# A change to a kernel

A Trainium2 kernel in raw Bass. Each change is traced through the code before it is run; then its result is given, and at the end why.

## The inputs

From the reference program:

~~~python
D_MODEL = 1024
BATCH = 1
SEQ = 128
DEPTH = 2
DEC_BATCH = 1
DEC_SEQ = 512
PAST_LEN = 128
GRID_W = 64
N_EVEN = (DEPTH + 1) // 2
N_ODD = DEPTH // 2
EPS = 1e-6
Q_BLOCK = 128
ROPE_BASE = 10000.0
B_HEADS = 8
B_KV_HEADS = 2
B_HEAD_DIM = 64
A_HEADS = 4
A_QK_DIM = 64
A_V_DIM = 128
A_CHUNK = 64
EVEN_IN = B_HEADS * B_HEAD_DIM + 2 * B_KV_HEADS * B_HEAD_DIM + A_HEADS * (2 * A_QK_DIM + 2 * A_V_DIM) + 4 * A_HEADS
EVEN_MIX = B_HEADS * B_HEAD_DIM + A_HEADS * A_V_DIM
C_HEADS = 8
C_Q_LORA = 384
C_KV_LORA = 256
C_NOPE = 64
C_ROPE = 32
C_V = 64
D_RNN = 512
RG_BLOCKS = 8
RG_BW = D_RNN // RG_BLOCKS
RG_C = 8.0
CONV_W = 4
CONV_LEFT = 2
ODD_IN = C_Q_LORA + C_KV_LORA + C_ROPE + 2 * D_RNN
ODD_MIX = C_HEADS * C_V + D_RNN
N_EXPERTS = 16
EXPERT_FF = 512
EC_CAPACITY = 2
kernel_name = 'hybrid_diffusion_prefix_step'
~~~

The reference program's inputs, by name, type and shape:

~~~text
x_prompt: float32 [1, 128, 1024]
x_sample: float32 [1, 512, 1024]
state_mlstm_C: float32 [1, 1, 2, 4, 64, 128]
state_mlstm_n: float32 [1, 1, 2, 4, 64]
state_mlstm_m: float32 [1, 1, 2, 4]
cache_gqa_k: float32 [1, 1, 128, 2, 64]
cache_gqa_v: float32 [1, 1, 128, 2, 64]
cache_mla_ckv: float32 [1, 1, 128, 256]
cache_mla_krope: float32 [1, 1, 128, 32]
state_rglru_h: float32 [1, 1, 2, 512]
c: float32 [1, 1024]
c_ctx: float32 [1024]
norm1_w: float32 [2, 1024]
norm2_w: float32 [2, 1024]
final_norm_w: float32 [1024]
ada_w: float32 [2, 1024, 6144]
ada_b: float32 [2, 6144]
ev_w_in: float32 [1, 1024, 2320]
ev_w_out: float32 [1, 1024, 1024]
gqa_q_norm: float32 [1, 64]
gqa_k_norm: float32 [1, 64]
mlstm_gate_b: float32 [1, 16]
mlstm_norm_w: float32 [1, 512]
od_w_in: float32 [1, 1024, 1696]
od_w_out: float32 [1, 1024, 1024]
mla_q_norm: float32 [1, 384]
mla_kv_norm: float32 [1, 256]
mla_w_uq: float32 [1, 384, 768]
mla_w_ukv: float32 [1, 256, 1024]
rg_conv_w: float32 [1, 4, 512]
rg_conv_b: float32 [1, 512]
rg_wa: float32 [1, 2, 8, 64, 64]
rg_ba: float32 [1, 2, 512]
rg_wx: float32 [1, 2, 8, 64, 64]
rg_bx: float32 [1, 2, 512]
rg_lambda: float32 [1, 2, 512]
router_w: float32 [2, 1024, 16]
exp_w_gate: float32 [2, 16, 1024, 512]
exp_w_up: float32 [2, 16, 1024, 512]
exp_w_down: float32 [2, 16, 512, 1024]
~~~

## The kernel

This version passes the check below. Parts that the changes do not touch are left out, as marked.

~~~python
import itertools
import math
from contextlib import ExitStack
import concourse.bass as bass
from concourse import mybir
F32 = mybir.dt.float32
F32R = mybir.dt.float32r
U32 = mybir.dt.uint32
I32 = mybir.dt.int32
BF16 = mybir.dt.bfloat16
ALU = mybir.AluOpType
ACT = mybir.ActivationFunctionType
AX = mybir.AxisListType
P = 128
D = 1024
KD = D // P
NS, NP = 512, 128
NT = NS + NP
TILES = NT // P
ST = NS // P
# ... lines 21 to 32 left out
CH, CQL, CKVL, CNOPE, CROPE, CV = 8, 384, 256, 64, 32, 64
# ... lines 34 to 38 left out
CAPS, CAPP = NS * 2 // NE, NP * 2 // NE
CAP = CAPS + CAPP
FB = FF // P
class Steps:
    def __init__(self, eng, sem):
        self.eng, self.sem, self.n = eng, sem, 0
    def __call__(self, ins):
        self.n += 1
        ins.then_inc(self.sem, 1)
        return self.n
    def wait(self):
        self.eng.wait_ge(self.sem, self.n)
# ... lines 51 to 54 left out
    def __init__(self, ap, at=0):
        self.ap, self.at = ap, at
# ... lines 57 to 68 left out
def build(nc, A, O):
    ctx = ExitStack()
    with ctx:
# ... lines 72 to 79 left out
        def sem(name):
            in_use.append(nc.alloc_semaphore(name))
            return in_use[-1]
# ... lines 83 to 93 left out
        xT = sb("xT", [P, KD, NT])
        xr = sb("xr", [P, TILES, D])
        proj = sb("proj", [P, TILES, PROJ_W])
        ident = sb("ident", [P, P])
        small = sb("small", [P, 640])
        hold = sb("hold", [P, 2, D])
        psum = ctx.enter_context(nc.psum_tensor("psum", [P, 8, 512], F32))
        def bank(n, w=512):
            return psum[:, n, 0:w]
# ... lines 103 to 117 left out
        xm = sb("xm", [P, 2, D])
# ... lines 119 to 128 left out
        def load_bias(sp, c, loaded):
            l, j = CHUNKS[c]
            for g in range(GRP):
                at = j * 2048 + g * 512
                sp.dma_start(modrow[32 * g:32 * g + 2, c % 2, :], A["ada_b"][l:l + 1, at:at + 512].to_broadcast([2, 512])).then_inc(loaded, 16)
# ... lines 134 to 144 left out
        NCUT = len(FRONT_CUTS)
# ... lines 146 to 175 left out
        onehot_dh, onehot_step, onehot_dt, pick_raw, spread = (gtab[:, a:b] for a, b in ((0, 8), (8, 13), (13, 23), (23, 75), (75, 127)))
# ... lines 177 to 200 left out
        def front():
            s = {n: sem("f0_" + n) for n in ("consts", "cin", "silu", "fixed", "ada", "row_act", "row_dve", "modT", "modcol", "recip", "diag", "tmp", "tmpa", "xhigh",
# ... lines 203 to 206 left out
            s_p = [sem(f"f0_p{i}") for i in range(NMOD)]
            s_ada = [sem(f"f0_ada{k}") for k in range(KD)]
            x_in = [sem(f"f0_x{t}") for t in range(TILES)]
            w_in = [sem(f"f0_w{i}") for i in range(NCUT)]
# ... lines 211 to 219 left out
            N = NCUT * TILES
            weights = [front_weight(i) for i in range(NCUT)]
            by_act = [1 if n // TILES in (0, 4) or n % 2 == 0 else 0 for n in range(N)]
# ... lines 223 to 260 left out
            def heads(x):
                return x.rearrange("p (h d) -> p h d", d=BD)
            with nc.Block("front") as block:
                @block.sync
                def _(sp):
# ... lines 266 to 295 left out
                    sp.dma_start(gate_b, A["mlstm_gate_b"].to_broadcast([P, 16])).then_inc(s["gb"], 16)
# ... lines 297 to 332 left out
                def _(pe):
# ... lines 334 to 378 left out
                    def gate(step):
# ... lines 380 to 389 left out
                        elif step == 3:
                            pe.wait_ge(s["S"], 1)
                            pe.matmul(psum[0:GR, 5, 16:21], spread[0:8, :], S8[0:8, :], start=True, stop=True).then_inc(s["mp"], 1)
# ... lines 393 to 445 left out
                def _(act):
                    own = Steps(act, s["aown"])
                    def root(t):
                        act.wait_ge(x_in[t], 16)
                        act.activation(junk, xr[:, t, :], ACT.Square, accum_out=ssq[:, t:t + 1]).then_inc(s["ssq"], 1)
                        act.wait_ge(s["ssq"], t + 1)
                        act.activation(rstd[:, t:t + 1], ssq[:, t:t + 1], ACT.Sqrt, scale=1.0 / D, bias=EPS).then_inc(s["root"], 1)
# ... lines 453 to 459 left out
                    def evict(n):
# ... lines 461 to 469 left out
                        elif i == 3:
                            act.activation(proj[:, t, C_KA:C_KA + 256], src[:, 0:256], ACT.Copy, scale=AQ ** -0.5).then_inc(s["half"], 1)
# ... lines 472 to 476 left out
                    def gate(step):
# ... lines 478 to 482 left out
                        elif step == 3:
                            act.wait_ge(s["gM"], 2)
                            act.activation(g_w1[0:GR], g_m[0:GR], ACT.Exp, scale=-1.0, bias=mp52[0:GR]).then_inc(s["gE"], 1)
                            act.activation(g_en[0:GR], g_en[0:GR], ACT.Exp, scale=-1.0).then_inc(s["gE"], 1)
# ... lines 487 to 499 left out
                    for what, n in plan:
# ... lines 501 to 507 left out
                        elif what == "apply":
# ... lines 509 to 513 left out
                            for k in range(4, KD):
                                ins = act.activation(xm[:, n % 2, k * P:(k + 1) * P], bank(5 + 2 * (n % 2))[:, (k - 4) * P:(k - 3) * P], ACT.Identity,
                                                     scale=modcol[:, 1, k, c:c + 1], bias=modcol[:, 0, k, c:c + 1])
# ... lines 517 to 519 left out
                            act.activation(xTh[:, :, n * P:(n + 1) * P], xm[:, n % 2, :].rearrange("p (k c) -> p k c", k=KD), ACT.Copy).then_inc(s["xhigh"], 1)
# ... lines 521 to 526 left out
                        elif what == "norm_a":
# ... lines 528 to 533 left out
                            act.activation(hroot[:, 10 * n:10 * n + 10], hsum[:, 10 * n:10 * n + 10], ACT.Sqrt, scale=1.0 / BD, bias=EPS).then_inc(s["hroot"], 1)
# ... lines 535 to 537 left out
                def _(dve):
                    own = Steps(dve, s["own"])
                    mown = Steps(dve, s["mown"])
                    def apply(t):
# ... lines 542 to 549 left out
                        dve.tensor_tensor(xTl[:, t], xm[:, t % 2, :].rearrange("p (k c) -> p k c", k=KD), xTh[:, :, t * P:(t + 1) * P], ALU.subtract).then_inc(s["xlow"], 1)
# ... lines 551 to 616 left out
                            dve.sem_inc(s["S"], 1)
# ... lines 618 to 677 left out
                    for what, n in plan:
# ... lines 679 to 683 left out
                        elif what == "xs":
                            dve.wait_ge(s["root"], n + 1)
                            dve.reciprocal(rstd[:, n:n + 1], rstd[:, n:n + 1]).then_inc(s["recip"], 1)
# ... lines 687 to 700 left out
                        elif what == "norm_a":
                            dve.wait_ge(s["sq"], n + 1)
                            dve.tensor_reduce(hsum[:, 10 * n:10 * n + 10], heads(roped[:, n % 2, :]), AX.X, ALU.add).then_inc(s["hsum"], 1)
# ... lines 704 to 716 left out
                def _(pool):
# ... lines 718 to 724 left out
                    for t in range(ST):
# ... lines 726 to 731 left out
                        for u in range(2):
                            for a in range(2):
                                pool.tensor_tensor(o[:, :, a, u, :], x[:, :, a, 1 - u, :], sn[:, a, u, :].unsqueeze(1).to_broadcast([P, 10, 16]), ALU.mult).then_inc(s["rot"], 1)
# ... lines 735 to 737 left out
        def mlstm():
            s = {n: sem("ml_" + n) for n in ("kw", "upd", "carry", "qw", "qt", "qc", "ow",
# ... lines 740 to 763 left out
            with nc.Block("mlstm") as block:
                @block.gpsimd
                def _(pool):
                    for n, (d, i) in enumerate(steps):
# ... lines 768 to 770 left out
                        pool.tensor_tensor(QW[:, n % 2, :].rearrange("p (h d) -> p h d", d=AQ), proj[:, t, C_QA:C_QA + AH * AQ].rearrange("p (h d) -> p h d", d=AQ),
                                           col(1, d, t, 0, AH).unsqueeze(2).to_broadcast([P, AH, AQ]), ALU.mult).then_inc(s["qw"], 1)
                    for t in range(TILES):
                        pool.tensor_tensor(OA[:, t], OA[:, t], w, ALU.mult).then_inc(s["ow"], 1)
                    halves = Steps(pool, s["halves"])
                    both = (slice(0, 64), slice(64, P))
                    def key_halves(g):
                        own, other = both[g], both[1 - g]
                        halves.link(pool.tensor_copy(k_low[g][own], kT[g][own]))
                        halves(pool.tensor_copy(k_high[g][other], k_low[g][own]))
                        halves.link(pool.tensor_tensor(k_low[g][own], kT[g][own], k_low[g][own], ALU.subtract))
                        halves(pool.tensor_copy(k_high[g][own], kT[g][own]))
                        halves.link(pool.tensor_copy(k_low[g][other], k_low[g][own]))
                    key_halves(0)
                    halves.link(pool.tensor_copy(q_pair[0:64, 0:4], qT[0:64]))
                    halves.link(pool.tensor_tensor(q_pair[64:P, 0:4], qT[0:64], q_pair[0:64, 0:4], ALU.subtract))
                    key_halves(1)
                @block.tensor
                def _(pe):
# ... lines 790 to 807 left out
                    def bounds(i, d):
# ... lines 809 to 811 left out
                        pe.matmul(bank(2 + d).rearrange("p (i n) -> p i n", i=4), identb[:, :], maskb[:, d, :].unsqueeze(1).to_broadcast([P, 4, P]),
                                  start=True, stop=False, skip_group_check=True)
                        for n in range(4):
                            r, j = n // 2, n % 2
                            mm = pe.matmul(psum[:, 2 + d, n * P:(n + 1) * P], pick[0:64 + GR, 32 * d + AH * t + 2 * j + r:32 * d + AH * t + 2 * j + r + 1].to_broadcast([64 + GR, P]), nm_r[0:64 + GR, :],
# ... lines 817 to 856 left out
                    for i, t in enumerate(order):
# ... lines 858 to 878 left out
                def _(act):
# ... lines 880 to 888 left out
                    def forward(i):
                        act.wait_ge(s["dn"], 2 * i + 1)
                        for n in range(4):
                            r, j = n // 2, n % 2
                            h = 2 * j + r
                            cp = act.activation(HA[:, order[i], h * AV:(h + 1) * AV], psum[:, 4 + r, j * 129:j * 129 + AV], ACT.Copy, scale=dn[:, n:n + 1])
                        cp.then_inc(s["fwd"], 1)
                    def squares(i):
# ... lines 897 to 899 left out
                        for h in range(AH):
                            ins = act.activation(sq[:, h * AV:(h + 1) * AV], HA[:, order[i], h * AV:(h + 1) * AV], ACT.Square,
                                                 accum_out=ssq[:, 4 * i + h:4 * i + h + 1])
                        ins.then_inc(s["sq"], 1)
                    for n, (d, i) in enumerate(steps):
# ... lines 905 to 909 left out
                    for i in range(TILES):
                        if i + 1 < TILES:
                            exponent(i + 1, 0)
                        if i == TILES - 1:
                            act.wait_ge(s["sq"], i)
                            act.activation(rs[:, 0:4 * i], ssq[:, 0:4 * i], ACT.Sqrt, scale=1.0 / AV, bias=EPS).then_inc(s["root"], 1)
# ... lines 916 to 920 left out
                    act.activation(rs[:, 4 * TILES - 4:4 * TILES], ssq[:, 4 * TILES - 4:4 * TILES], ACT.Sqrt, scale=1.0 / AV, bias=EPS).then_inc(s["last_root"], 1)
                    for n, t in enumerate(order):
                        act.wait_ge(s["turned"], n + 1)
                        act.activation(xT[:, 4:8, t * P:(t + 1) * P], bank(n % 4).rearrange("p (k c) -> p k c", k=4), ACT.Copy).then_inc(s["copied"], 1)
                @block.vector
                def _(dve):
                    own = Steps(dve, s["own"])
                    def weigh_keys(u):
# ... lines 929 to 932 left out
                        dve.tensor_tensor(KW[:, u % 4], proj[:, t, C_KA:C_KA + AH * AQ].rearrange("p (h d) -> p h d", d=AQ),
                                          col(3, d, t, 0, AH).unsqueeze(2).to_broadcast([P, AH, AQ]), ALU.mult).then_inc(s["kw"], 1)
# ... lines 935 to 953 left out
                    def divisors(i, d):
# ... lines 955 to 964 left out
                        dve.reciprocal(own4, own4).then_inc(s["dn"], 1)
# ... lines 966 to 993 left out
                        divisors(i, 0)
                        weights(i + 1, 0)
                        divisors(i, 1)
                        backward(i)
                        weights(i + 1, 1)
                    divisors(last, 0)
                    dve.wait_ge(s["root"], 1)
                    own.link(dve.reciprocal(rs[:, 0:4 * last], rs[:, 0:4 * last]))
                    dve.wait_ge(s["ow"], TILES)
                    gated(0)
                    divisors(last, 1)
                    backward(last)
                    for n in range(1, last):
                        gated(n)
                    dve.wait_ge(s["last_root"], 1)
                    own.link(dve.reciprocal(rs[:, 4 * last:4 * TILES], rs[:, 4 * last:4 * TILES]))
                    gated(last)
                @block.sync
                def _(sp):
                    sp.wait_ge(s["carry"], len(sums))
                    for d in range(2):
                        for r in range(2):
                            sp.dma_start(O[2][0, 0, d, r::2].rearrange("j d e -> d j e"), carryp[r * 64:r * 64 + 64, d, :, 0:AV]).then_inc(s["h"], 16)
                            with nc.allow_non_contiguous_dma(reason="words"):
                                sp.dma_start(O[3][0, 0, d, r::2].rearrange("j (d e) -> d j e", e=1), carryp[r * 64:r * 64 + 64, d, :, AV:AV + 1]).then_inc(s["h"], 16)
                    with nc.allow_non_contiguous_dma(reason="words"):
# ... lines 1020 to 1031 stand in the diff
            NSL = len(slots)
# ... lines 1033 to 1053 stand in the diff
                    if "sync" in extra:
                        extra["sync"](sp, s["p"])
                @block.tensor
# ... lines 1057 to 1063 stand in the diff
                            pe.wait_ge(s["c1"], wides(u))
# ... lines 1065 to 1070 stand in the diff
                            pe.wait_ge(s["c1"], ST * (2 * pair + 2))
                            if pair >= 1:
                                pe.wait_ge(s["out"], 2 * pair)
                        part = slice(c * 256, (c + 1) * 256)
                        for r in range(2):
                            h = 2 * pair + r
                            if j < TILES:
                                pe.matmul(psum[64 * r:64 * r + 64, 6 + c, 0:256], v_of(h, 0, j), slots[h % NSL][:, j, part], start=(j == 0), stop=(j == TILES - 1))
                            else:
# ... lines 1080 to 1086 stand in the diff
                            if i >= 2:
                                pe.wait_ge(s["p"], i - 1)
                            if "gpsimd" in extra and t == 0 and h >= 4:
                                pe.wait_ge(s["halves"], 2 * (h - 3))
                            parts = k_of(h, t)
                            for a in range(2 if wide[i] else 1):
                                w = slice(a * HALF, (a + 1) * HALF) if wide[i] else slice(0, short + P)
# ... lines 1094 to 1131 stand in the diff
                                dve.wait_ge(s["o"], (h - NSL) // 2 + 1)
                            if wide[u]:
                                dve.tensor_copy(slots[h % NSL][:, 0:3, t * P:(t + 1) * P], psum[:, 4, 0:3 * P].rearrange("p (b c) -> p b c", c=P)).then_inc(s["c0"], 1)
                            else:
# ... lines 1136 to 1168 stand in the diff
                    if "scalar_end" in extra:
                        extra["scalar_end"](act)
                @block.gpsimd
# ... lines 1172 to 1187 stand in the diff
        wv_low = ring_r[:, 0:2 * 4096].rearrange("p (k n) -> p k n", k=KD)
        wv_high = ring_r[:, 2 * 4096:4 * 4096].rearrange("p (k n) -> p k n", k=KD)
        SPLIT_FIRST = ((0, 1, 2), (3, 4, 5, 6))
        def out_splits(l, s):
            def scalar_end(act):
                act.wait_ge(s["w"], 16)
                for k in SPLIT_FIRST[l]:
                    act.activation(wv_high[:, k, :], wv[:, k, :], ACT.Copy).then_inc(s["high"], 1)
            def vector_end(dve):
                for n, k in enumerate(SPLIT_FIRST[l]):
                    dve.wait_ge(s["high"], n + 1)
                    dve.tensor_tensor(wv_low[:, k, :], wv[:, k, :], wv_high[:, k, :], ALU.subtract).then_inc(s["low"], 1)
            return {"scalar_end": scalar_end, "vector_end": vector_end}
        def out_loads(l, w_out, s):
            def issue(sp, scored):
                sp.dma_start(wv, w_out.rearrange("(k p) n -> p k n", p=P)).then_inc(s["w"], 16)
                if l == 0:
                    for cond in range(2):
                        sp.dma_start(hold[:, cond, :], mod_rows[l, cond:cond + 1, 2 * D:3 * D].to_broadcast([P, D])).then_inc(s["gm"], 16)
                for t in range(TILES):
                    if l == 0:
                        sp.wait_ge(scored, TILES * (((t + 1) * D - 1) // NT + 1))
                    if l:
                        src = x_rows[t * P:(t + 1) * P, :]
                    else:
                        src = A["x_sample"][0, t * P:(t + 1) * P, :] if t < ST else A["x_prompt"][0]
                    sp.dma_start(xr[:, t, :], src).then_inc(s["x"], 16)
                if l:
                    for cond in range(2):
                        sp.dma_start(hold[:, cond, :], mod_rows[l, cond:cond + 1, 2 * D:3 * D].to_broadcast([P, D])).then_inc(s["gm"], 16)
# ... lines 1218 to 1223 left out
        PLACE_OF = {w: m for m, w in enumerate(EXPERT_ORDER)}
        assert place["xT"] == place["ring"] + 4 * 6 * 4096 and place["xr"] == place["xT"] + 4 * KD * NT
        assert place["xm"] == place["hold"] + 4 * 2 * D
        PROJ_SLOT = (TILES * PROJ_W - 4096) // 8 * 8
        SLOT_AT = [("ring", 4 * 4096), ("ring", 5 * 4096), ("proj", PROJ_SLOT), ("ring", 3 * 4096), ("ring", 2 * 4096), ("ring", 0), ("ring", 4096),
                   ("xT", 0), ("xT", 4096), ("hold", 0)]
        NSLOT = len(SLOT_AT)
        wraw = [nc.alloc_sbuf_tensor_at(f"wraw{i}", [P, 4096], F32, offset=place[n] + 4 * at) for i, (n, at) in enumerate(SLOT_AT)]
# ... lines 1232 to 1241 left out
        def expert_semaphores(l):
            return [sem(f"x{l}_w{i}") for i in range(NSLOT)]
# ... lines 1244 to 1247 left out
        def out_and_route(l, early, ready, following, x_in, final_w=None):
            s = {n: sem(f"o{l}_{n}") for n in ("mods", "mm", "gx", "x", "sq", "root", "own", "xm", "turned", "copied",
                                              "lg", "mx", "ex", "pt", "pown", "recip", "aff", "affT", "top", "it", "st", "row0", "row1", "stp", "rowp",
                                              "whigh", "wlow", "xhigh", "xlow", "mrow", "rwm", "shifted", "picked", "chosen", "pick")}
            HALF, B0 = NS // 2, 32
# ... lines 1253 to 1272 left out
            table = small[:, 40:44]
            token_of, slot_of = small[:, 48:48 + TILES], small[0:CAPS, 56:57]
            ssq, rstd, mxs, sums = small[:, 0:5], small[:, 8:13], small[:, 16:21], small[:, 24:29]
# ... lines 1276 to 1279 left out
            def logits(pe, t):
                pe.wait_ge(s["copied"], 2 * t + 2)
                dst = lg[0][:, t * NE:(t + 1) * NE] if t < ST else lg[1]
                for k in range(KD):
                    mm = pe.matmul(dst, xT[:, k, t * P:(t + 1) * P], rwm[t // ST][:, k, :], start=(k == 0), stop=(k == KD - 1))
# ... lines 1285 to 1293 left out
            trunk = ((soft_s, lg[0].rearrange("p (h j e) -> p j h e", h=2, j=2), (2, 2),
                      rstd[:, 0:ST].rearrange("p (h j) -> p j h", h=2), mxs[:, 0:ST].rearrange("p (h j) -> p j h", h=2), sums[:, 0:ST].rearrange("p (h j) -> p j h", h=2),
                      shift_v[:, 0:1, :].unsqueeze(1).to_broadcast([P, 2, 2, NE])),
                     (soft_p, lg[1].rearrange("p (t e) -> p t e", e=NE), (1,),
                      rstd[:, PT:TILES], mxs[:, PT:TILES], sums[:, PT:TILES], shift_v[:, 1:2, :]))
            def softmax_start(dve, own, c):
                soft, v, shape, scale, top, _, shift = trunk[c]
# ... lines 1301 to 1304 left out
                own.link(dve.tensor_tensor(soft, v, scale.unsqueeze(1 + len(shape)).to_broadcast(full), ALU.mult))
                own.link(dve.tensor_tensor(soft, soft, shift, ALU.add))
                own.link(dve.tensor_reduce(top, soft, AX.X, ALU.max))
                dve.tensor_tensor(soft, soft, top.unsqueeze(1 + len(shape)).to_broadcast(full), ALU.subtract).then_inc(s["mx"], 1)
            def softmax_end(dve, own, c):
# ... lines 1310 to 1312 left out
                own.link(dve.reciprocal(total, total))
                dve.tensor_tensor(soft, soft, total.unsqueeze(1 + len(shape)).to_broadcast([P, *shape, NE]), ALU.mult).then_inc(s["aff"], 1)
# ... lines 1315 to 1328 left out
            def root(act, t):
                act.wait_ge(s["x"], 2 * (t + 1))
                act.activation(junk, xr[:, t, :], ACT.Square, accum_out=ssq[:, t:t + 1]).then_inc(s["sq"], 1)
                act.wait_ge(s["sq"], t + 1)
                act.activation(rstd[:, t:t + 1], ssq[:, t:t + 1], ACT.Sqrt, scale=1.0 / D, bias=EPS).then_inc(s["root"], 1)
            def exponent(act, c):
                act.wait_ge(s["mx"], c + 1)
# ... lines 1336 to 1347 left out
            spread = bank(6)[:, 256:256 + CAPS + 2 * CAPP]
            def columns(t, a, b):
                return xr[:, t, :].rearrange("p (d k) -> p k d", k=KD)[:, a:b, :]
            def tensor_choice(pe, selected):
                logits(pe, PT)
                pe.wait_ge(s["picked"], 1)
                pe.matmul(spread[:, 0:CAPS], slot_of.to_broadcast([CAPS, P]), ident[0:CAPS, 0:CAPS], start=True, stop=True).then_inc(s["it"], 1)
# ... lines 1355 to 1368 left out
            def tensor_chosen(pe):
                pe.wait_ge(s["top"], 2)
                for e in range(2):
                    at = CAPS + CAPP * e
                    pe.matmul(spread[:, at:at + CAPP], ident[0:NE, e:e + 1].to_broadcast([NE, P]), idxf[0:NE, CAPS:CAP], start=True, stop=True)
                pe.transpose(bank(7)[0:CAP, 0:NE], idxf[0:NE, :], ident[0:NE, 0:NE])
                pe.transpose(bank(7)[0:CAP, NE:2 * NE], vals[0:NE, :], ident[0:NE, 0:NE]).then_inc(s["it"], 1)
            def scalar_prompts(act):
# ... lines 1377 to 1382 left out
                act.activation(xm[:, PT % 2, :], xr[:, PT, :], ACT.Copy, scale=rstd[:, PT:TILES]).then_inc(s["xm"], 1)
                exponent(act, 1)
                act.activation(table[:, 3:4], ident[:, 0:1], ACT.Silu)
                act.wait_ge(s["xm"], TILES)
                act.dma_start(xm_rows[PT * P:(PT + 1) * P, :], xm[:, PT % 2, :]).then_inc(s["rowp"], 16)
            def vector_choice(dve, own):
# ... lines 1389 to 1392 left out
                own.link(dve.tensor_scalar(idxf[0:NE, CAPS:CAP], iu[0:NE, CAPS:CAP], float(NS), None, ALU.add))
                dve.sem_inc(s["top"], 1)
            def vector_chosen(dve):
                dve.wait_ge(s["it"], 4)
                dve.tensor_scalar(pick_p, spread[:, CAPS:CAPS + 2 * CAPP], token_of[:, PT:TILES], rstd[:, PT:TILES], ALU.is_equal, ALU.mult).then_inc(s["pick"], 1)
# ... lines 1398 to 1414 left out
            with nc.Block(f"out_{l}") as block:
                @block.sync
                def _(sp):
# ... lines 1418 to 1435 left out
                    sp.dma_start(shift_v.rearrange("p c e -> p (c e)"), shift_rows[l:l + 1].rearrange("a c e -> a (c e)").to_broadcast([P, 2 * NE])).then_inc(s["mrow"], 16)
                    for t in range(ST):
                        sp.wait_ge(s["x"], 2 * (t + 1))
                        sp.dma_start(x_rows[t * P:(t + 1) * P, :], xr[:, t, :]).then_inc(s["st"], 16)
                        sp.wait_ge(s["xm"], t + 1)
                        sp.dma_start(xm_rows[t * P:(t + 1) * P, :], xm[:, t % 2, :]).then_inc(s[f"row{t % 2}"], 16)
# ... lines 1442 to 1517 left out
                def _(dve):
                    own = Steps(dve, s["own"])
# ... lines 1520 to 1526 left out
                    def norm(t):
# ... lines 1528 to 1531 left out
                        dve.tensor_scalar(xm[:, t % 2, :], xr[:, t, :], rstd[:, t:t + 1], None, ALU.mult).then_inc(s["xm"], 1)
# ... lines 1533 to 1538 left out
                    def merge():
                        dve.wait_ge(s["it"], 2)
                        first, v_first, second, v_second = [bank(6 + n // 2)[0:CAPS, n % 2 * NE:(n % 2 + 1) * NE] for n in range(4)]
                        i_second, v2, take, d = [merged[0:CAPS, n, :] for n in range(4)]
# ... lines 1543 to 1590 left out
                    dve.reciprocal(rstd[:, PT:TILES], rstd[:, PT:TILES]).then_inc(s["recip"], 1)
                    dve.wait_ge(s["recip"], 1)
                    dve.wait_ge(s["it"], 3)
                    for t in range(ST):
                        dve.tensor_scalar(pick[:, t, :], spread[:, 0:CAPS], token_of[:, t:t + 1], rstd[:, t:t + 1], ALU.is_equal, ALU.mult).then_inc(s["pick"], 1)
# ... lines 1596 to 1609 left out
                def _(act):
                    def turn_copy(t):
                        for h in range(2):
# ... lines 1613 to 1615 left out
                            act.activation(xT[:, 4 * h:4 * h + 4, t * P:(t + 1) * P], bank(4 + h).rearrange("p (k c) -> p k c", k=4), ACT.Copy).then_inc(s["copied"], 1)
                    def rows_high(t):
                        if t >= 2:
                            act.wait_ge(s["mm"], 2 * (t - 1))
                        act.activation(xh[:, t % 2], xT[:, :, t * P:(t + 1) * P], ACT.Copy).then_inc(s["xhigh"], 1)
# ... lines 1621 to 1647 left out
        def experts(l, ready, routed, following, x_in, final_w=None):
            s = {n: sem(f"x{l}_{n}") for n in ("g2", "gat0", "gat1", "sel", "selc", "xT", "xk", "xca", "xcd", "hs", "hid", "hT", "hc", "gates",
# ... lines 1650 to 1669 left out
            def sync(sp):
                routed["sync_after"](sp, s["sel"])
                for c in range(2):
                    sp.dma_start(g2s[c * CAPS:(c + 1) * CAPS, :], mod_rows[l, 0:1, 5 * D + c * 512:5 * D + (c + 1) * 512].to_broadcast([CAPS, 512])).then_inc(s["g2"], 16)
                for q in range(4):
                    sp.dma_start(g2p[quad(q, CAPP), :], mod_rows[l, 1:2, 5 * D + q * QP:5 * D + (q + 1) * QP].to_broadcast([CAPP, QP])).then_inc(s["g2"], 16)
# ... lines 1676 to 1683 left out
                sp.dma_start(ids[0:CAP, :], A["token_ids"].to_broadcast([CAP, NT])).then_inc(s["ids"], 16)
                if final_w:
                    sp.dma_start(projf[:, D:2 * D], A["final_norm_w"].rearrange("(a n) -> a n", a=1).to_broadcast([P, D])).then_inc(final_w, 16)
# ... lines 1687 to 1689 left out
            def gpsimd(pool):
                def gather(e):
                    if e >= 3:
                        pool.wait_ge(s["xT"], 2 * e)
# ... lines 1694 to 1713 left out
            def tensor(pe):
                def turn_rows(e, rows):
                    for h in range(2):
                        for k in range(4):
                            mm = pe.transpose(bank(h)[:, k * CAP + rows.start:k * CAP + rows.stop], xg[rows, e % 2, 4 * h + k::KD], ident[rows, rows])
                        mm.then_inc(s["xT"], 1)
# ... lines 1720 to 1733 left out
                def first_hidden():
# ... lines 1735 to 1737 left out
                    mm.then_inc(s["xT"], 2)
# ... lines 1739 to 1741 left out
                    for n, k in enumerate((0, 4, 1, 5, 2, 6, 3, 7)):
# ... lines 1743 to 1752 left out
                        if n == 7:
# ... lines 1754 to 1756 left out
                            mm.then_inc(s["xT"], 2)
# ... lines 1758 to 1766 left out
                def into_hidden(e, h):
# ... lines 1768 to 1775 left out
                    for k in range(4 * h, 4 * h + 4):
                        pair = [wraw[m % NSLOT][:, k * 512:(k + 1) * 512] for m in (gate_at, up_at)]
# ... lines 1778 to 1788 left out
                def down(e):
# ... lines 1790 to 1795 left out
                    for f in range(FB):
                        pair = [wraw[m % NSLOT][:, f * D + c * 512:f * D + (c + 1) * 512] for c in range(2)]
# ... lines 1798 to 1816 left out
            def scalar(act):
                def modulate(e, conds):
                    for k in range(4):
                        for c in conds:
                            lo, hi = ((0, CAPS), (CAPS, CAP))[c]
                            ins = act.activation(xgT[:, e % 2, k, lo:hi], bank(0)[:, k * CAP + lo:k * CAP + hi], ACT.Identity,
                                                 scale=scale_of[:, c, k:k + 1], bias=shift_of[:, c, k:k + 1])
                    ins.then_inc(s["xca"], 1)
                def modulate_picked(k):
                    return act.activation(xgT[:, 0, k, 0:CAPS], bank(0)[:, k % 4 * P + k // 4 * CAPS:k % 4 * P + (k // 4 + 1) * CAPS], ACT.Identity,
                                          scale=scale_of[:, 0, k:k + 1], bias=shift_of[:, 0, k:k + 1])
                def modulate_prompts(k):
                    return act.activation(xgT[:, :, k, CAPS:CAP], bank(0)[:, 16 * k:16 * k + 2 * CAPP].rearrange("p (e n) -> p e n", e=2), ACT.Identity,
                                          scale=scale_of[:, 1, k:k + 1], bias=shift_of[:, 1, k:k + 1])
                def turned_rows(e):
                    act.wait_ge(s["xT"], 2 * e + 3)
# ... lines 1833 to 1851 left out
                act.wait_ge(s["xT"], 2)
# ... lines 1853 to 1857 left out
                act.wait_ge(s["xT"], 4)
# ... lines 1859 to 1877 left out
            def vector(dve, own):
# ... lines 1879 to 1892 left out
                def turned_rows(e):
                    dve.wait_ge(s["xT"], 2 * e + 4)
# ... lines 1895 to 1928 left out
                dve.wait_ge(s["xT"], 2)
# ... lines 1930 to 1933 left out
                dve.wait_ge(s["xT"], 4)
# ... lines 1935 to 1997 left out
        ra, rb = xtc(ST, CH * CROPE), xtc(ST, CH * CROPE)
# ... lines 1999 to 2024 left out
        def odd_ahead():
            s = {n: sem("n1a_" + n) for n in ("rows", "turnrows", "par", "own", "whigh", "w0", "w1", "w2")}
# ... lines 2027 to 2051 left out
            def vector_before(dve):
                own = Steps(dve, s["own"])
# ... lines 2054 to 2056 left out
                for c in range(2):
                    scale = par[:, 2 * KD * c + KD:2 * KD * (c + 1)]
# ... lines 2059 to 2072 left out
        def odd_front(x_in):
            s = {n: sem("n1_" + n) for n in ("zero", "rg", "tabs", "wxg", "ck", "kvw", "wuq", "whigh", "wlow", "diag", "tmpa", "ab", "sel", "add", "sc", "q",
# ... lines 2075 to 2095 left out
            N = len(units)
# ... lines 2097 to 2126 left out
            with nc.Block("odd_front") as block:
# ... lines 2128 to 2160 left out
                def _(pe):
# ... lines 2162 to 2234 left out
                    def query(n):
                        t, c = n // 2, n % 2
                        if n == 0:
                            pe.wait_ge(s["wuq"], 16)
                            pe.wait_ge(s["act"], act_done(N - 1))
# ... lines 2240 to 2292 left out
                def _(act):
                    own = Steps(act, s["aown"])
                    own(act.activation(small[:, 44:45], ident[:, 0:1], ACT.Sqrt))
                    def root(t):
                        act.wait_ge(s["add"], t + 1)
                        act.activation(junk, xr[:, t, :], ACT.Square, accum_out=ssq[:, t:t + 1]).then_inc(s["ssq"], 1)
                        act.wait_ge(s["ssq"], t + 1)
                        act.activation(rstd[:, t:t + 1], ssq[:, t:t + 1], ACT.Sqrt, scale=1.0 / D, bias=EPS).then_inc(s["root"], 1)
# ... lines 2301 to 2372 left out
                    for what, n in plan:
# ... lines 2374 to 2383 left out
                        elif what == "apply":
# ... lines 2385 to 2388 left out
                            for k in range(4, KD):
                                ins = act.activation(xm[:, n % 2, k * P:(k + 1) * P], bank(5 + 2 * (n % 2))[:, (k - 4) * P:(k - 3) * P], ACT.Identity,
                                                     scale=par[:, c + KD + k:c + KD + k + 1], bias=par[:, c + k:c + k + 1])
# ... lines 2392 to 2450 left out
                    own = Steps(dve, s["own"])
# ... lines 2452 to 2597 left out
                        pool.tensor_tensor(xT[:, 4 + f, :], xg[:, f, :], th[2 * f], ALU.mult).then_inc(s["sum"], 1)
# ... lines 2599 to 2736 left out
~~~

## The check

Each version is built for the chip and then run in the instruction-level simulator with its race detector on. The run must end, and the outputs must be finite and agree with the reference within bounds. A version can fail by a data race, a semaphore race, a deadlock, NaN or inf, wrong values, a read of memory that it has not written, or a refusal by the build. The simulator fills memory that was never written with NaN and refuses most reads of bytes that still belong to an earlier tile.

## Change 1, to the kernel above

~~~diff
--- before.py
+++ after.py
@@ -1020,12 +1020,15 @@
                         sp.dma_start(O[4][0, 0].rearrange("d (h e) -> (d h) e", e=1), mn8[0:8]).then_inc(s["h"], 16)
                     sp.wait_ge(s["h"], 16 * 9)
         def attention(name, heads, scale, q_of, k_of, v_of, slots, tmp, extra=None, short=0):
-            s = {n: sem(f"{name}_{n}") for n in ("s", "max", "p", "sum", "n", "na", "t", "c0", "c1", "o", "out", "own", "halves")}
+            s = {n: sem(f"{name}_{n}") for n in ("s", "max", "p", "sum", "t", "c0", "c1", "o", "out", "own", "halves", "spread", "rb")}
             extra = extra or {}
-            NB = 5
+            NB, LAG = 4, 2
+            PAIR = 2 * TILES
             four = tmp(4, NT)
-            Pb = [four[:, n, :] for n in range(4)] + [xm[:, 1, 0:NT]]
-            mx, nb, rsum, rr = (small[:, 300 + 8 * i:300 + 8 * i + NB] for i in range(4))
+            Pb = [four[:, n, :] for n in range(NB)]
+            mx, nb = (small[:, 300 + 8 * i:300 + 8 * i + NB] for i in range(2))
+            rsum, rr = (small[:, 320 + 24 * i:320 + 24 * i + 2 * PAIR].rearrange("p (a n) -> p a n", a=2) for i in range(2))
+            recip_rows = xm[:, 1, 0:NT]
             units = [(h, t) for h in range(heads) for t in range(TILES)]
             wide = [t < ST for _, t in units]
             N = len(units)
@@ -1033,21 +1036,14 @@
             HALF = NT // 2
             STEPS = ((0,), (1,), (2,), (3,), (4, 5), (6,), (7,), (8,), (9, 10), ())
             ctxT = xm[:, 0, 0:4 * P].rearrange("p (h n) -> p h n", h=4)
+            SPREAD_AT = ((5, 256), (5, 384), (6, 256), (6, 384), (7, 384))
             def scores(u):
                 b = 2 * (u % 2)
                 return psum[:, b:b + 2, 0:HALF] if wide[u] else psum[:, b, short:short + P]
             def rows(u):
                 return Pb[u % NB].rearrange("p (a n) -> p a n", a=2) if wide[u] else Pb[u % NB][:, 0:P]
-            def by_act(u):
-                return u % TILES == 3
             def wides(u):
                 return u - u // TILES
-            def wait_rows(eng, u):
-                before = (u + TILES - 4) // TILES
-                if by_act(u):
-                    eng.wait_ge(s["na"], before + 1)
-                else:
-                    eng.wait_ge(s["n"], u - before + 1)
             with nc.Block(name) as block:
                 @block.sync
                 def _(sp):
@@ -1057,7 +1053,7 @@
                 def _(pe):
                     def turn(u):
                         h, t = units[u]
-                        wait_rows(pe, u)
+                        pe.wait_ge(s["p"], u + 1)
                         if u >= 1:
                             pe.wait_ge(s["c0"], u)
                         if wides(u):
@@ -1065,6 +1061,15 @@
                         for j in range(TILES if wide[u] else 1):
                             mm = pe.transpose(psum[:, 4 + j // 3, (j % 3) * P:(j % 3 + 1) * P], Pb[u % NB][:, j * P:(j + 1) * P], ident[:, :])
                         mm.then_inc(s["t"], 1)
+                    def spread_recips(pair):
+                        pe.wait_ge(s["sum"], pair + 1)
+                        if pair:
+                            pe.wait_ge(s["rb"], pair)
+                        for t, (b, at) in enumerate(SPREAD_AT):
+                            for r in range(2):
+                                c = TILES * r + t
+                                mm = pe.matmul(psum[64 * r:64 * r + 64, b, at:at + P], rr[:, pair % 2, c:c + 1].to_broadcast([P, 64]), ident[:, :], start=True, stop=True)
+                        mm.then_inc(s["spread"], 1)
                     def values(pair, j, c):
                         if j == 0 and c == 0:
                             pe.wait_ge(s["c0"], TILES * (2 * pair + 2))
@@ -1080,7 +1085,7 @@
                                 mm = pe.matmul(psum[64 * r:64 * r + 64, 7, 256:256 + P], v_of(h, PT, 0), ctxT[:, h % 4, :], start=True, stop=True)
                         if j == TILES:
                             mm.then_inc(s["o"], 1)
-                    for i in range(N + NB - 1):
+                    for i in range(N + LAG):
                         if i < N:
                             h, t = units[i]
                             b = 2 * (i % 2)
@@ -1094,38 +1099,40 @@
                                 for n, k in enumerate(parts):
                                     mm = pe.matmul(psum[:, b + a, 0:w.stop - w.start], q_of(h, t), k[:, w], start=(n == 0), stop=(n == len(parts) - 1))
                             mm.then_inc(s["s"], 1)
-                        if i >= NB - 1:
-                            u = i - NB + 1
+                        if i >= LAG:
+                            u = i - LAG
                             turn(u)
-                            if u >= 2 * TILES:
-                                for n in STEPS[u % (2 * TILES)]:
-                                    values(u // (2 * TILES) - 1, n // 2, n % 2)
-                    for n in range(2 * TILES + 1):
+                            if u >= PAIR:
+                                if u % PAIR == 0:
+                                    spread_recips(u // PAIR - 1)
+                                for n in STEPS[u % PAIR]:
+                                    values(u // PAIR - 1, n // 2, n % 2)
+                    spread_recips(heads // 2 - 1)
+                    for n in range(PAIR + 1):
                         values(heads // 2 - 1, n // 2, n % 2)
                 @block.vector
                 def _(dve):
-                    if "vector" in extra:
-                        extra["vector"](dve)
                     own = Steps(dve, s["own"])
                     def take(pair):
                         dve.wait_ge(s["o"], pair + 1)
-                        dve.tensor_copy(xT[:, pair, 0:256], psum[:, 6, 0:256]).then_inc(s["out"], 1)
-                        dve.tensor_copy(xT[:, pair, 256:NT], psum[:, 7, 0:NT - 256]).then_inc(s["out"], 1)
-                    for i in range(N + NB - 1):
+                        dve.wait_ge(s["rb"], pair + 1)
+                        dve.tensor_tensor(xT[:, pair, 0:256], psum[:, 6, 0:256], recip_rows[:, 0:256], ALU.mult).then_inc(s["out"], 1)
+                        dve.tensor_tensor(xT[:, pair, 256:NT], psum[:, 7, 0:NT - 256], recip_rows[:, 256:NT], ALU.mult).then_inc(s["out"], 1)
+                    for i in range(N + LAG):
                         if i < N:
                             dve.wait_ge(s["s"], i + 1)
                             own.link(dve.tensor_reduce(mx[:, i % NB:i % NB + 1], scores(i), AX.XY if wide[i] else AX.X, ALU.max))
                             if i >= NB:
                                 dve.wait_ge(s["p"], i - NB + 1)
                             dve.tensor_scalar(nb[:, i % NB:i % NB + 1], mx[:, i % NB:i % NB + 1], -scale, None, ALU.mult).then_inc(s["max"], 1)
-                        if 1 <= i <= N:
-                            u = i - 1
-                            dve.wait_ge(s["p"], u + 1)
-                            if u >= NB:
-                                wait_rows(dve, u - NB)
-                            dve.reciprocal(rr[:, u % NB:u % NB + 1], rsum[:, u % NB:u % NB + 1]).then_inc(s["sum"], 1)
-                        if i >= NB - 1:
-                            u = i - NB + 1
+                        if i % PAIR == 1 and i > PAIR:
+                            pair = i // PAIR - 1
+                            dve.wait_ge(s["p"], PAIR * (pair + 1))
+                            if pair >= 2:
+                                dve.wait_ge(s["spread"], pair - 1)
+                            dve.reciprocal(rr[:, pair % 2, 0:PAIR], rsum[:, pair % 2, 0:PAIR]).then_inc(s["sum"], 1)
+                        if i >= LAG:
+                            u = i - LAG
                             h, t = units[u]
                             dve.wait_ge(s["t"], u + 1)
                             if t == 0 and h >= NSL:
@@ -1136,33 +1143,39 @@
                                 if h >= 4:
                                     dve.wait_ge(s["o"], (h - 4) // 2 + 1)
                                 dve.tensor_copy(ctxT[:, h % 4, :], psum[:, 4, 0:P]).then_inc(s["c0"], 1)
-                            if u % (2 * TILES) == 9 and u > 9:
-                                take(u // (2 * TILES) - 1)
+                            if u % PAIR == PAIR - 1 and u > PAIR:
+                                take(u // PAIR - 1)
                     if "vector_end" in extra:
                         extra["vector_end"](dve)
                     take(heads // 2 - 1)
                 @block.scalar
                 def _(act):
-                    if "scalar" in extra:
-                        extra["scalar"](act)
-                    for i in range(N + NB - 1):
-                        if i >= NB - 1 and wide[i - NB + 1]:
-                            u = i - NB + 1
+                    def copy_recips(pair):
+                        act.wait_ge(s["spread"], pair + 1)
+                        if pair:
+                            act.wait_ge(s["out"], 2 * pair)
+                        act.activation(recip_rows[:, 0:NS].rearrange("p (a n) -> p a n", a=2), psum[:, 5:7, 256:512], ACT.Copy)
+                        act.activation(recip_rows[:, NS:NT], psum[:, 7, 384:512], ACT.Copy).then_inc(s["rb"], 1)
+                    for i in range(N + LAG):
+                        if i >= LAG and wide[i - LAG]:
+                            u = i - LAG
                             h, t = units[u]
                             act.wait_ge(s["t"], u + 1)
                             if t == 0 and h >= NSL:
                                 act.wait_ge(s["o"], (h - NSL) // 2 + 1)
                             act.activation(slots[h % NSL][:, 3:TILES, t * P:(t + 1) * P], psum[:, 5, 0:2 * P].rearrange("p (b c) -> p b c", c=P), ACT.Copy).then_inc(s["c1"], 1)
+                            if u % PAIR == 3 and u > PAIR:
+                                copy_recips(u // PAIR - 1)
                         if i < N:
+                            pair, c = divmod(i, PAIR)
                             act.wait_ge(s["max"], i + 1)
                             if i >= NB:
                                 act.wait_ge(s["t"], i - NB + 1)
+                            if c == 0 and pair >= 2:
+                                act.wait_ge(s["sum"], pair - 1)
                             act.activation(rows(i), scores(i), ACT.Exp, bias=nb[:, i % NB:i % NB + 1], scale=scale,
-                                           accum_out=rsum[:, i % NB:i % NB + 1]).then_inc(s["p"], 1)
-                        if 1 <= i <= N and by_act(i - 1):
-                            u = i - 1
-                            act.wait_ge(s["sum"], u + 1)
-                            act.activation(Pb[u % NB], Pb[u % NB], ACT.Copy, scale=rr[:, u % NB:u % NB + 1]).then_inc(s["na"], 1)
+                                           accum_out=rsum[:, pair % 2, c:c + 1]).then_inc(s["p"], 1)
+                    copy_recips(heads // 2 - 1)
                     act.wait_ge(s["s"], N)
                     if "gpsimd" in extra:
                         act.wait_ge(s["halves"], 8)
@@ -1172,16 +1185,8 @@
                 def _(pool):
                     if "gpsimd" in extra:
                         halves = Steps(pool, s["halves"])
-                    for u in range(N):
-                        if "gpsimd" in extra and u % TILES == 0 and u // TILES < 4:
-                            if u:
-                                pool.wait_ge(s["n"], u - (u + TILES - 4) // TILES)
-                            extra["gpsimd"](pool, halves, u // TILES)
-                        if by_act(u):
-                            continue
-                        pool.wait_ge(s["sum"], u + 1)
-                        w = NT if wide[u] else P
-                        pool.tensor_scalar(Pb[u % NB][:, 0:w], Pb[u % NB][:, 0:w], rr[:, u % NB:u % NB + 1], None, ALU.mult).then_inc(s["n"], 1)
+                        for j in range(4):
+                            extra["gpsimd"](pool, halves, j)
         idx = sb("idx", [CAP, NE], I32)
         gate = sb("gate", [CAP, NE])
         wv = ringf[:, 0:2 * 4096].rearrange("p (k n) -> p k n", k=KD)
~~~

### Trace

1. Hunks in the diff's order.
   - Semaphores: `n` and `na` go, `spread` and `rb` come.
   - Buffers: `NB` goes from 5 to 4 and `LAG = 2` is new. `Pb` loses `xm[:, 1, 0:NT]`, which becomes `recip_rows`. `rsum` and `rr` become two sets of ten columns of `small`, at 320 and 344.
   - `SPREAD_AT` names spare columns of banks 5, 6 and 7. `by_act` and `wait_rows` go.
   - PE: `turn` waits on `p`, and `spread_recips` is new.
   - DVE: one reciprocal per pair, and `take` multiplies by `recip_rows`. The hook `vector` goes.
   - ACT: `copy_recips` is new, normalising copies go, and the hook `scalar` goes.
   - Pool: only the four `extra["gpsimd"]` calls remain.

2. Are the `small` columns legal? The base 320 + 24*0 covers 320 to 339, and 344 covers 344 to 363; `mx` and `nb` take 300 to 303 and 308 to 311. All lie inside 640 and are disjoint from each other. Other tenants of 332 to 363 are in left-out lines. `recip_rows` is 640 of the 1024 columns of `xm` half 1, formerly the fifth row buffer; `ctxT` lies in half 0.

3. Is the row buffer reuse ordered? Exp of unit 4 writes slot 0 after `act.wait_ge(s["t"], i - NB + 1)` = 1, so unit 0 has been transposed. Unit 39 waits for `t` 36, which covers unit 35 in slot 3. `turn(u)` reads after `p` u + 1. The `nb` slot is rewritten only after `p` i - 3. These lines order the buffers.

4. Are the sums indexed rightly? With 8 heads, N = 40 and PAIR = 10. Unit 17 is pair 1, c 7, so head 3, t 2. The spread uses `c = TILES * r + t` = 5 + 2 = 7, which agrees. The matmul gives out[m, n] = sum over k of rr[k] ident[k, n] = rr[n], the same on the 64 partitions of that head. Banks 5 and 6, columns 256 to 511, become recip columns 0 to 511, and bank 7 columns 384 to 511 become 512 to 639. These match the query order in `take`. Each tensor_tensor has one PSUM input, which the Trainium skill's PSUM page permits.

5. Reuse of the two sets: unit 20 (pair 2) waits for `sum` 1, after the reciprocal of pair 0 read set 0. The reciprocal of pair 2 waits for `spread` 1. `copy_recips(1)` waits for `out` 2, so `take(0)` has read `recip_rows`. Every data byte of the new path has a wait.

6. Can the waits form a cycle? DVE trips 11, 21, 31 and 41 release `sum` 1 to 4; the last is reached because N + LAG = 42. PE reaches u = 10 in trip 12 and spreads pair 0. ACT copies it at u = 13. `values(0, ...)` ends at u = 18 with `o` 1, and `take(0)` runs at u = 19. At u = 20 the spread waits for `rb` 1, already due. At the end PE spreads pair 3, ACT waits for `out` 6, set by `take(2)` at u = 39, and copies. `vector_end` follows ACT's end, then `take(3)`. No cycle appears.

7. Do the spread matmuls' start flags damage an accumulation? At u % 10 == 0 the previous pair's eleven value steps have been issued, the last two at u % 10 == 8. The new pair's first value matmul comes after the spread. Its own `start` clears bits, not data, so the spare columns keep the reciprocals. The values stay right.

8. Does any engine touch a bank while PE writes it? In PE trip 12, `turn(10)` waits for `c1` wides(10) = 8, then transposes into bank 4 and bank 5 columns 0 to 255 and increments `t` to 11. `spread_recips(0)` follows at once: it waits for `sum` 1 and, with pair 0, nothing else. Its first four matmuls write bank 5 columns 256 to 511 on all partitions. ACT in trip 12 waits for `t` 11 and reads `psum[:, 5, 0:2 * P]`. `sum` 1 was given in DVE trip 11, before that read. ACT's `c1` for unit 10 is awaited only by `turn(11)`. So the read of bank 5 and the write of bank 5 have no order.

9. Do disjoint columns excuse it? The PSUM page says a collision goes by bank and 32-partition quadrant, disjoint columns included, and that the hardware raises an error and does not arbitrate. All quadrants are shared here. This is a bank conflict.

10. Does the reading side repeat it? At u = 13 ACT increments `c1` and then runs `copy_recips(0)`, reading `psum[:, 5:7, 256:512]` and bank 7. Its wait, `spread` 1, holds nothing back on PE. PE may meanwhile issue `turn(14)` into bank 5, since `c1` was raised before the copy, and `values(0, 1, 1)`, `values(0, 2, 0)` and so on into banks 7 and 6. No PE wait on `rb` stands before u = 20. A second set of unordered bank pairs.

11. And `take`? `take(0)` on DVE runs after the `c0` of unit 19. Of DVE's signals `turn(20)` waits for `c0` 20 only, and `spread_recips(1)` then writes bank 6 column 256 on while DVE may read bank 6 columns 0 to 255. The wait on `out` comes later, in `values(1, 0, 0)`. A third pair.

12. Removed pool waits: the `s["n"]` wait paced the `extra["gpsimd"]` calls. What those calls overwrite is in left-out lines. PE still waits for `halves` 2 * (h - 3) for h from 4 on. No finding there. Callers of the dropped `vector` and `scalar` hooks are not printed; `out_splits` supplies only the `_end` hooks.

13. Weighing. Byte by byte the change is well ordered, its arithmetic is right and no deadlock shows. The fault is that spare columns of banks 5, 6 and 7 are shared while another engine works in those banks: first the spread into bank 5 against ACT's read of unit 10, then `copy_recips` against `values` and `turn`, then `take` against the next spread. A checker that looks only at bytes would let it through, which keeps a pass quite possible. By the bank rule, the forecast is a data race in the form of a PSUM bank conflict.

Verdict before the run: it fails with a data race (chance of passing: 48 in 100).

### Result

The version failed with a data race.

~~~text
PsumBankConflict: PSUM bank conflict (core 0): Activation READ(psum) and the earlier PE WRITE(psum) both use PSUM bank 5, partitions 0-31, and nothing orders them: the earlier instruction is PE instruction #1236 and engine Activation is only synchronized with PE instructions through #1233.
Prior Instruction I-2945 :  PE Matmult out=[dt.float32@psum_set+2944:[[4096, 64], [1, 128]]] in=[dt.float32@ident_set:[[128, 128], [1, 128]], dt.float32@small_set+345:[[640, 128], [0, 64]]] start_tensor_calc=True stop_tensor_calc=True tile_size=(128, 64) tile_position=(0, 0) 
Current Instruction I-3792 : ACT Activation wait:S[gqa_t]>=11 out=[dt.float32@ring_set+13184:[[24576, 128], [512, 2], [1, 128]]] in=[dt.float32@psum_set+2560:[[4096, 128], [1, 256]], 0, 1, 0] func=ActivationFunctionType.Copy  update:S[gqa_c1]++1
~~~

## Trying a fix

Step 8 found this pair: PE #1236 is the bank 5 matmul of `spread_recips(0)` (pair 0, c 1, partitions 0-63), and the Activation READ waiting for `gqa_t` 11 copies unit 10. Steps 10 and 11 name the same slip in `copy_recips` and `take`. Spread and copy need sole use of banks 5 to 7.

~~~diff
--- before.py
+++ after.py
@@ -1065,5 +1065,5 @@
                         pe.wait_ge(s["sum"], pair + 1)
                         if pair:
-                            pe.wait_ge(s["rb"], pair)
+                            pe.wait_ge(s["out"], 2 * pair)
                         for t, (b, at) in enumerate(SPREAD_AT):
                             for r in range(2):
@@ -1071,4 +1071,5 @@
                                 mm = pe.matmul(psum[64 * r:64 * r + 64, b, at:at + P], rr[:, pair % 2, c:c + 1].to_broadcast([P, 64]), ident[:, :], start=True, stop=True)
                         mm.then_inc(s["spread"], 1)
+                        pe.wait_ge(s["rb"], pair + 1)
                     def values(pair, j, c):
                         if j == 0 and c == 0:
@@ -1102,8 +1103,8 @@
                         if i >= LAG:
                             u = i - LAG
+                            if u >= PAIR and u % PAIR == 0:
+                                spread_recips(u // PAIR - 1)
                             turn(u)
                             if u >= PAIR:
-                                if u % PAIR == 0:
-                                    spread_recips(u // PAIR - 1)
                                 for n in STEPS[u % PAIR]:
                                     values(u // PAIR - 1, n // 2, n % 2)
@@ -1160,4 +1161,6 @@
                         if i >= LAG and wide[i - LAG]:
                             u = i - LAG
+                            if u >= PAIR and u % PAIR == 0:
+                                copy_recips(u // PAIR - 1)
                             h, t = units[u]
                             act.wait_ge(s["t"], u + 1)
@@ -1165,6 +1168,4 @@
                                 act.wait_ge(s["o"], (h - NSL) // 2 + 1)
                             act.activation(slots[h % NSL][:, 3:TILES, t * P:(t + 1) * P], psum[:, 5, 0:2 * P].rearrange("p (b c) -> p b c", c=P), ACT.Copy).then_inc(s["c1"], 1)
-                            if u % PAIR == 3 and u > PAIR:
-                                copy_recips(u // PAIR - 1)
                         if i < N:
                             pair, c = divmod(i, PAIR)
~~~

Before `turn(10)`, PE has already waited for `c1` 8, so bank 5 is free. `out` frees banks 6 and 7 from `take`, and `rb` keeps PE away until ACT has copied. The new risk is a cycle: ACT copies before waiting for `t` 11, PE needs only `p` 11 and `sum` 1, and `take(0)` needs nothing after `turn(19)`, so none shows. Left-out users of `small` and of the Pool hook remain a risk. Chance of passing: 82 in 100.

The patched version passed the check.

The pass confirms the order against ACT's copies and `take`. No run tested the `out` and `rb` waits or the moves singly, and the patched version was not run on a chip. It cures the fault and keeps the change, but gives up overlap: PE holds `turn(10)` and later work until `copy_recips(0)` ends. Spreading after `turn(10)`, with waits for `c1` 9, `out` and `rb` and with `copy_recips(0)` right after ACT's copy of unit 10, was another place; no run tried it.

## Why change 1 failed

The columns are disjoint, but the deciding rule is bank by 32-partition quadrant, stated by the message and by the Trainium skill's PSUM page. Before the change only `turn` wrote bank 5, behind its wait for `c1`, and `values` refilled banks 6 and 7 behind `out`. A chip would be harmed where the two accesses overlap in time: that page measures an error and mostly wrong data for colliding readers.

The trace in hindsight. Step 8 decided it.

Step 10 is false at "issue `turn(14)` into bank 5": unit 14 has t = 4, is narrow, and its one transpose goes to bank 4. Bank 5 is next written by `turn(15)`, in PE trip 17, after the wait for `p` 16, whose exp ACT issues after `copy_recips(0)`. The race of `values` in banks 6 and 7 with that copy stands by the code, as does step 11's; no run reported either. Step 13 repeats "`values` and `turn`", of which only `values` holds.

The patched version has neither further fault: PE waits for `out` before each spread after the first, and for `rb` before its next write. Step 12 rested on left-out lines. The result settles step 13's doubt: for these accesses of two engines to PSUM the checker counts bank and quadrant, not bytes.

To carry over. When a change parks new data in spare columns of a PSUM bank, list every other engine's access to that bank and quadrant and find the wait ordering each pair, disjoint columns included.
